# A change to a kernel

A Trainium2 kernel in raw Bass. Each change is traced through the code before it is run; then its result is given, and at the end why.

## The inputs

From the reference program:

~~~python
D_MODEL = 1024
BATCH = 1
SEQ = 256
DEPTH = 2
CHUNK = 64
N_MIXERS = 2
HEAD_SIZE = 64
N_HEADS = D_MODEL // HEAD_SIZE
D_FF = 4 * D_MODEL
CONV_WIDTH = 3
D_DECAY_LORA = 64
D_AAA_LORA = 64
D_MV_LORA = 32
D_GATE_LORA = 160
N_CONV_LAYERS = (DEPTH + 1) // 2
N_RWKV_LAYERS = DEPTH // 2
N_VRES = max(N_RWKV_LAYERS - 1, 0)
N_MOD = 6
NORM_EPS = 1e-6
GN_EPS = 64e-5
Q_BLOCK = 128
HEAD_DIM = 64
A_HEADS = D_MODEL // HEAD_DIM
A_KV_HEADS = 4
IDX_HEADS = 8
IDX_DIM = 64
TOPK_MAX = 256
B_HEADS = D_MODEL // HEAD_DIM
D_FF_2 = 4 * D_MODEL
ROPE_THETA = 10000.0
EPS = 1e-6
N_A = DEPTH // 2
N_B = DEPTH - N_A
A_Q = A_HEADS * HEAD_DIM
A_KV = A_KV_HEADS * HEAD_DIM
A_QI = IDX_HEADS * IDX_DIM
A_IN = A_Q + 2 * A_KV + A_QI + IDX_DIM + IDX_HEADS
A_SPLITS = [A_Q, A_Q + A_KV, A_Q + 2 * A_KV, A_Q + 2 * A_KV + A_QI, A_Q + 2 * A_KV + A_QI + IDX_DIM]
B_QK = B_HEADS * HEAD_DIM
B_KV_IN = 2 * B_QK + B_HEADS
_drawn_inputs = setup_inputs
def setup_inputs(seed=0):
    out = dict(first_inputs(seed))
    for name, value in second_inputs(seed + 1).items():
        if name != "x":
            out[name + "_2"] = value
    return out
def setup_inputs(seed=0):
    import zlib
    import numpy as np
    out = dict(_drawn_inputs(seed))
    spreads = {}
    factors = {'rw_w1': 6.603,
     'rw_w2': 5.769,
     'rw_a0': 2.797,
     'rw_a1': 3.127,
     'rw_a2': 2.884,
     'rw_ln_w': 2.964,
     'rw_ln_b': 4.306,
     'g_kv_2': 29.45,
     'g_attn_b_2': 28.976,
     'g_mlp_2': 4.816,
     'g_final_2': 30.468}
    for name, (base, spread) in spreads.items():
        noise = np.random.default_rng([zlib.crc32(name.encode()), seed]).standard_normal(out[name].shape)
        drawn = base * np.exp(spread * noise) if base else spread * noise
        out[name] = __import__('jax').numpy.asarray(drawn.astype(out[name].dtype))
    for name, factor in factors.items():
        out[name] = (out[name] * factor).astype(out[name].dtype)
    return out
~~~

## The kernel

This version passes the check below. Parts that the changes do not touch are left out, as marked.

~~~python
import itertools
from contextlib import ExitStack
import concourse.bass as bass
import numpy as np
from concourse import mybir
ALU = mybir.AluOpType
ACT = mybir.ActivationFunctionType
F32 = mybir.dt.float32
F32R = mybir.dt.float32r
AX_X = mybir.AxisListType.X
P = 128
SEQ = 256
# ... lines 13 to 19 left out
PAIRS = HEADS // 2
SLOTS = PAIRS // 2
CHUNK = 64
CHUNKS = SEQ // CHUNK
# ... lines 24 to 52 left out
def constant_table():
# ... lines 54 to 81 left out
    tok = np.arange(QT)[None, :, None] * P + i[:, None, None]
# ... lines 83 to 86 left out
def build(nc, A, out):
    with ExitStack() as ctx:
# ... lines 89 to 137 left out
        def c_(name):
            lo, hi = CONST_COLS[name]
            i = max(i for i in range(3) if CONST_AT[i] <= lo)
            return const[i][:, lo - CONST_AT[i]:hi - CONST_AT[i]]
        ident, mean_w, ones_w, head_ones, head_mean, rot_w = (c_(n) for n in ("ident", "mean", "ones", "head_ones", "head_mean", "rot"))
        level_t = c_("level_t").rearrange("p (j q) -> p j q", j=6)
# ... lines 144 to 189 left out
        PACKED = [P, 2, CHUNKS, CHUNK]
        DOUBLE = [P, 2, CHUNKS, 2 * CHUNK]
# ... lines 192 to 202 left out
        v_tok, inv_t, bk_tok = [], [], []
# ... lines 204 to 207 left out
        nb_t, nk_t = ([pair_new(f"{n}{i}", DOUBLE) for i in range(2)] for n in ("nb_t", "nk_t"))
        ar = [scratch_new("ar0", DOUBLE)]
        b_fm, k_fm = (scratch_new(n, PACKED) for n in ("b_fm", "k_fm"))
# ... lines 211 to 213 left out
        n_m = [scratch_new(f"n_m{i}", PACKED) for i in range(2)]
# ... lines 215 to 217 left out
        t1 = at("t1", PACKED, rstd_off)
# ... lines 219 to 249 left out
        acc = [ctx.enter_context(nc.psum_tensor(f"acc{i}", [P, 2, SEQ], F32)) for i in range(4)]
        un_pair = ctx.enter_context(nc.psum_tensor("un", [P, 2, 2, SEQ], F32))
        side_pair = ctx.enter_context(nc.psum_tensor("side", [P, 2, 2, SEQ], F32))
        un = [un_pair[:, i, :, :] for i in range(2)]
# ... lines 254 to 268 left out
        def flat(b):
            return b[:, :, :].rearrange("p a s -> p (a s)")
        def bank4(b):
            return b[:, :, :].rearrange("p a s -> p (a s)").rearrange("p (c q) -> p c q", c=CHUNKS)
# ... lines 273 to 304 left out
        U_RWV = add_dense(A["rw_w_rkv"][0, 2], D)
# ... lines 306 to 330 left out
        BESIDE_SLOT = (U_RWV + 2, U_RWV + 3)
# ... lines 332 to 339 left out
        SLOT_SET = (2, 0, 1, 0)
        SLOT_AR = (0, 1, 2, 0)
# ... lines 342 to 372 left out
        hi_made, lo_made, unit_done, un_free = (sem(n) for n in ("hi_made", "lo_made", "unit_done", "un_free"))
# ... lines 374 to 438 left out
        for j in WKV_LEVELS:
            wkv_prepare += [("t1", j, 0), ("t1", j, 1), ("dx", j, 0), ("dx", j, 1)]
        WKV_CHAIN_AFTER = (0, 1, 1, 5, 6, 8, 11, 12, 14, 16, 18, 20)
        wkv_chain = [(step, c, 0) for c in range(CHUNKS) for step in ("rhs", "u", "sy")]
        WKV_STEPS = []
        for n, step in enumerate(wkv_prepare):
            WKV_STEPS.append(step)
# ... lines 446 to 450 left out
        def late(m, j):
            return joined(m, j)[:, :, 1, :]
        def wkv_steps(slot):
            for step, j, q in WKV_STEPS:
                chain_step = step in ("rhs", "u", "sy")
                if 0 <= slot - chain_step < SLOTS:
                    yield step, slot - chain_step, j, q
        HEAD = (slice(0, HD), slice(HD, P))
        def pair_banks(b, p):
            if b == 0 and p == 1:
                return acc[2], acc[3]
            return (acc[0], acc[1]) if p < (PAIRS_BESIDE if b else A_BESIDE) else (un[0], un[1])
        four_banks = (acc[3], acc[2], acc[3], un[0])
        def two_pairs(b, at_=0):
            return flat(b)[:, at_:at_ + P].rearrange("p (q s) -> p q s", q=2)
        def half_bank(b, at_):
            return flat(b)[:, 2 * P * at_:2 * P * (at_ + 1)].rearrange("p (c q) -> p c q", c=CHUNKS)
# ... lines 468 to 474 left out
        def _(sp):
            def load_unit(u):
                if u >= NSTAGE:
                    sp.wait_ge(lo_made, 2 * (u - NSTAGE + 1))
                if u == BESIDE_SLOT[0] + NSTAGE:
                    sp.wait_ge(sem("y_done"), CHUNKS)
                if u == BESIDE_SLOT[1] + NSTAGE:
# ... lines 482 to 551 left out
        g_done, v_done, gk_done, tok_done, tok_out, inv_ready, lak_ready, chain_input = (
            sem(n) for n in ("g_done", "v_done", "gk_done", "tok_done", "tok_out", "inv_ready", "lak_ready", "chain_input"))
        nm_ready, t1_done, t1_out, dx_done = (sem(n) for n in ("nm_ready", "t1_done", "t1_out", "dx_done"))
# ... lines 555 to 569 left out
        def _(pool):
# ... lines 571 to 573 left out
            def link(ins):
                count[0] += 1
                ins.then_inc(chain, 1)
                pool.wait_ge(chain, count[0])
# ... lines 578 to 589 left out
            def build_bk(s):
# ... lines 591 to 594 left out
                G.tensor_tensor(b_fm[:].rearrange("p q c s -> p (q c s)"), rw_a[:, t, :].rearrange("p q s -> p (q s)"),
# ... lines 596 to 598 left out
            def build_ar(s):
                if s == 2:
                    pool.wait_ge(lo_made, 2 * (BESIDE_SLOT[1] + 1))
# ... lines 602 to 604 left out
                m, nkk, wc = packed(ar[SLOT_AR[s]][:]), in_chunks(rw_kk[:, t, :]), in_chunks(w_cum[:])
                G.tensor_copy(m[:, :, 0:1], nkk[:, :, 0:1])
                G.tensor_tensor(m[:, :, 1:CHUNK], nkk[:, :, 1:CHUNK], wc[:, :, 0:CHUNK - 1], ALU.mult)
                link(G.tensor_tensor(m[:, :, CHUNK:2 * CHUNK], in_chunks(rw_r[:, t, :]), wc, ALU.mult))
# ... lines 609 to 625 left out
                G.tensor_tensor(rw_v[:, t, :], rw_v[:, t, :], g_wkv[:, t, :], ALU.mult).then_inc(bonus_gated, 1)
            def group_add(j):
                pool.wait_ge(scaled, j + 1)
                pool.wait_ge(bonus_gated, j + 1)
                t = slice(*GN_GROUPS[j])
                G.tensor_tensor(rw_k[:, t, :], rw_k[:, t, :], rw_v[:, t, :], ALU.add).then_inc(group_done, 1)
            pool.wait_ge(const_mid_in, 16)
            for s in range(SLOTS):
# ... lines 634 to 647 stand in the diff
                if s >= 2:
                    group_gate(s - 2)
                    group_add(s - 2)
                gate_products(s)
            group_weigh(2)
            group_gate(2)
            group_gate(3)
            group_add(2)
# ... lines 656 to 658 left out
            for r in range(N_ROPE):
# ... lines 660 to 665 left out
                if r in (ROPE_K, ROPE_Q, ROPE_Q + 1):
                    u = U_QA + 1 + r - ROPE_K
                    pool.wait_ge(rope_done, r + 1)
                    pool.wait_ge(lo_made, 2 * u)
                    for s in range(2):
# ... lines 671 to 673 left out
                        ins.then_inc(lo_made, 1)
# ... lines 675 to 683 left out
        def _(act):
            A_ = nc.scalar.activation
            def split_half(u, s):
# ... lines 687 to 694 left out
                if u == U_F:
                    A_(four_of(w_hi[u % 2], half), four_times(stage[u % NSTAGE], half), ACT.Copy).then_inc(hi_made, 1)
                    return
                A_(w_hi[u % 2][:, half, 0:n], stage[u % NSTAGE][:, half, 0:n], ACT.Copy).then_inc(hi_made, 1)
# ... lines 699 to 703 left out
            def link(ins):
                count[0] += 1
                ins.then_inc(chain, 1)
                act.wait_ge(chain, count[0])
# ... lines 708 to 726 left out
            def scale_high(n, a):
                if n in TURNED:
                    act.wait_ge(rms_ready, QT * n + a + 1)
                    A_(x_piece(xs_of(n), a, 1), x_piece(x, a, 1), ACT.Copy, scale=rms[:, a:a + 1]).then_inc(xs_high_made, 1)
# ... lines 731 to 768 left out
            def tiles_high(n, tiles, dst, gain_):
                for t in tiles:
# ... lines 771 to 773 left out
                    elif dst is z_hi:
                        act.wait_ge(h_lo_made, H_BASE[n] + h_lows(n, t if t < 4 else t + 2))
                    A_(dst[:, t, :], raw_tile(t), ACT.Copy, scale=gain_[:, t:t + 1]).then_inc(h_hi_made, 1)
# ... lines 777 to 804 left out
            def norm_split(n, gain_, shift, later=None, between=None):
                base = H_BASE[n]
                for t in range(KT):
# ... lines 808 to 815 left out
                    A_(h_hi[:, t, :], tmp[:, t, :], ACT.Copy).then_inc(h_hi_made, 1)
                if later is not None:
                    split(later)
            def row_copy(r, low, high):
                act.wait_ge(row_done, r + 1)
                A_(gate_rows[r][:, 0:HALF], flat(low), ACT.Copy)
                A_(gate_rows[r][:, HALF:D], flat(high), ACT.Copy).then_inc(row_out, 1)
            def z_split(zc, j):
                act.wait_ge(zf_ready, zf_count(zc))
                A_(z_hi[:, 2 * j:2 * j + 2, :], zf[zc % 2][:], ACT.Copy).then_inc(z_hi_made, 1)
            def evac(u, v, dst, scale=1.0):
                act.wait_ge(unit_done, u + 1)
                A_(dst, un[v % 2][:], ACT.Copy, scale=scale).then_inc(un_free, 1)
            def mlp(m, n_next, gain_next=None):
                u, v, zc = U_MLP[m], V_MLP[m], Z_MLP[m]
                for g in range(GROUPS):
                    for j in range(UPD):
                        uu = u + 2 * UPD * g + j
                        if m == 0:
                            act.wait_ge(unit_done, uu + 1)
                            A_(relu_b[j % 2][:], un[(v + j) % 2][:], ACT.Relu).then_inc(relu_ready, 1)
                        else:
                            act.wait_ge(unit_done, uu + 1)
                            A_(up_sum[j % 2][:], up_pair[j % 2][:, :, 1, :], ACT.Copy).then_inc(low_copied, 1)
# ... lines 840 to 850 left out
                        if g == 0 and m >= 2:
# ... lines 852 to 855 left out
                            elif j == 2:
# ... lines 857 to 862 left out
                    elif n_next in DEFERRED:
# ... lines 864 to 866 left out
            def copy_set(i):
# ... lines 868 to 876 left out
                A_(ada_row[i % 2][:], ada_sums(i)[:, i % 2, :], ACT.Copy).then_inc(ada_copied, 1)
# ... lines 878 to 885 left out
            for j in range(12):
# ... lines 887 to 893 left out
                if j == 9:
                    row_copy(0, acc[0], acc[1])
# ... lines 896 to 899 left out
            def mix_split(m):
                act.wait_ge(mix_ready, m + 1)
                A_(mix_dst[m // KT][:, m % KT, :], mixf[:, m % 4, :], ACT.Copy).then_inc(mix_hi, 1)
# ... lines 903 to 909 left out
            def wkv_build(s):
                if s:
                    act.wait_ge(built, s)
                t = slice(2 * s, 2 * s + 2)
                A_(w_cum[:], rw_c[:, t, :], ACT.Exp, scale=-DECAY).then_inc(exp_ready, 1)
                A_(w_inv[:], rw_c[:, t, :], ACT.Exp, scale=DECAY).then_inc(exp_ready, 1)
            def lora1_outs():
                act.wait_ge(lora1_done, 1)
                A_(lora_tok[:, :, 0:RD], side_row[:, :, 0:RD], ACT.Tanh).then_inc(lora1_out, 1)
                A_(lora_tok[:, :, RD:P], side_row[:, :, RD:P], ACT.Copy).then_inc(lora1_out, 1)
# ... lines 920 to 922 left out
            def lora1_turned_out():
                act.wait_ge(lora1_turned, 1)
                A_(lora_h[:, 0:2, :], stat_ps[:, :, :], ACT.Copy).then_inc(lora1_out, 1)
                A_(lora_h[:, 2, :], misc[:, 0, :], ACT.Copy).then_inc(lora1_out, 1)
            def lora2_outs(half):
                for n in range(4):
# ... lines 929 to 931 left out
                    A_(rw_a[:, t, :], acc[n // 2][:, n % 2, :], ACT.Sigmoid, bias=vecT[:, VEC_A0 + t:VEC_A0 + t + 1]).then_inc(lora2_out, 1)
                    A_(rw_c[:, t, :], acc[2 + n // 2][:, n % 2, :], ACT.Sigmoid, bias=vecT[:, VEC_W0 + t:VEC_W0 + t + 1]).then_inc(lora2_out, 1)
# ... lines 934 to 944 left out
            for j in range(8):
# ... lines 946 to 964 left out
                if j == 7:
# ... lines 966 to 968 left out
                    wkv_build(0)
                    inverse_norms(1)
            evac(U_RWV, V_RKV + 8, rw_v[:, 0:2, :])
            for k in range(4):
                act.wait_ge(lora2_done, 4 + k + 1)
                A_(g_wkv[:, 2 * k:2 * k + 2, :], acc[k][:], ACT.Copy).then_inc(lora2_out, 1)
            split(U_RWV + 2)
            evac(U_RWV + 1, V_RKV + 9, rw_v[:, 2:4, :])
            chunk_ends = rw_c[:].rearrange("p (t two) (c s) -> p two t c s", two=2, c=CHUNKS)[:, :, :, :, CHUNK - 1]
# ... lines 978 to 981 left out
            def cross_operands(s, half):
                if half == 0:
                    act.wait_ge(built, s + 1)
                    if s == 0:
                        act.wait_ge(lo_made, 2 * (BESIDE_SLOT[1] + 1))
                    if s >= 2:
                        act.wait_ge(y_done, CHUNKS * (s - 1))
                A_(ar_crossed[s][HEAD[1 - half]], ar[SLOT_AR[s]][HEAD[half], 1, :, :], ACT.Copy).then_inc(chain_input, 1)
            def value_evac(j, bank):
                act.wait_ge(unit_done, U_RWV + j + 1)
                act.wait_ge(sem("rw_ready"), 2)
                A_(rw_v[:, 2 * j:2 * j + 2, :], bank[:], ACT.Copy).then_inc(un_free, 1)
            def beside_steps(slot, n):
# ... lines 995 to 1005 left out
                if slot < SLOTS and n in CROSSED_AT[min(slot, 1)]:
                    cross_operands(slot, CROSSED_AT[min(slot, 1)].index(n))
            def rw_split(j):
# ... lines 1009 to 1012 left out
                act.wait_ge(y_done, CHUNKS * (SLOTS - 1 if j < 2 else SLOTS))
                A_(z_hi[:, 2 * j:2 * j + 2, :], rw_k[:, 2 * j:2 * j + 2, :], ACT.Copy).then_inc(z_hi_made, 1)
            def group_step(step, j):
                t = slice(*GN_GROUPS[j])
                if step == "high":
                    rw_split(j)
                elif step == "square":
                    act.wait_ge(y_out, CHUNKS * (j + 1))
                    A_(rw_kk[:, t, :], y_wkv[:, t, :], ACT.Square).then_inc(ycsq_ready, 1)
                elif step == "ln":
                    act.wait_ge(gn_var_done, j + 1)
                    link(A_(rw_kk[:, t, :], gn_bank[:, :, :], ACT.Ln, bias=eps_group))
                elif step == "exp":
                    link(A_(rw_kk[:, t, :], rw_kk[:, t, :], ACT.Exp, scale=-0.5))
                elif step == "square_root":
                    A_(rw_r[:, t, :], rw_kk[:, t, :], ACT.Square).then_inc(gv_root, 1)
                else:
                    act.wait_ge(bonus_ready, j + 1)
                    for t in (2 * j, 2 * j + 1):
                        ins = A_(rw_v[:, t, :], rw_v[:, t, :], ACT.Identity, bias=vecT[:, VEC_LNB + t:VEC_LNB + t + 1])
                    ins.then_inc(bonus_shifted, 1)
# ... lines 1034 to 1051 stand in the diff
                    elif step == "u":
                        if 0 < j < CHUNKS - 1:
                            act.wait_ge(state_ready, (CHUNKS - 1) * s + j)
                            for m in range(2):
                                ins = A_(state_kept[:, m, :], state[(j - 1) % 2][:, m, :], ACT.Copy, scale=w_end[:, 2 * s + m, j:j + 1])
                            ins.then_inc(kept_ready, 1)
                        act.wait_ge(u_done, CHUNKS * s + j + 1)
                        A_(wkv_u[:], two_pairs(stat_ps, P), ACT.Copy).then_inc(u_out, 1)
# ... lines 1060 to 1085 left out
            def pair_scale(b, p):
                act.wait_ge(sum_ready, b + p + 1)
                for o in range(2):
                    m = pair_probs[p % 2][:, o, QUERY[0]]
                    ins = A_(m, m, ACT.Copy, scale=pair_stat[p % 2][:, 2, 0, o:o + 1])
                ins.then_inc(p0_ready, 1)
            def pair_turned_out(b, p):
# ... lines 1093 to 1095 left out
                for o in range(2):
                    ins = A_(pair_turned[:, o, :, :], flat((stat_ps, misc)[o])[:, 0:3 * P].rearrange("p (c q) -> p c q", c=3), ACT.Copy)
                ins.then_inc(pt_out, 1)
            def four_high(b, j):
                act.wait_ge(pv_done, b + 2 * j + 2)
                A_(z_hi[:, 2 * j:2 * j + 2, :], four_banks[j][:], ACT.Copy).then_inc(z_hi_made, 1)
            def rope_load(u, v, r, n, scale=1.0):
# ... lines 1103 to 1105 left out
                A_(rope_in[r % 2][:, 0:n, :], un[v % 2][:, 0:n, :], ACT.Copy, scale=scale).then_inc(un_free, 1)
            rope_load(U_KI, V_A, ROPE_KI, 1)
            split(U_KI + 2)
            for j in range(2):
                rope_load(U_QI + j, V_A + 1 + j, ROPE_QI + j, 2)
                if j == 1:
                    act.wait_ge(rope_done, ROPE_KI + 1)
                    A_(ki_fm[HD:P, 0, :], ki_fm[0:HD, 0, :], ACT.Copy).then_inc(ki_copied, 1)
                split(U_QI + j + 2)
            rope_load(U_KA, V_A + 3, ROPE_K, 2)
            def score_relus(qt):
                act.wait_ge(score_done, qt + 1)
                for n in range(IDX_HEADS // 2):
# ... lines 1119 to 1121 left out
                    A_(score_r[n % 2][:, :, 0:KEYS[qt]], acc[n][:, :, 0:KEYS[qt]], ACT.Relu).then_inc(score_relu, 1)
# ... lines 1123 to 1127 left out
            for a in range(QT):
                ins = A_(vA_tok[:, a, :], un[(V_A + 4) % 2][:, a, :], ACT.Copy, scale=rms_both[:, a:a + 1])
# ... lines 1130 to 1137 left out
            for o, src in enumerate(HEAD):
                for to in HEAD:
                    A_(by_tile[to, :, o, :], kA_fm[src, :, :], ACT.Copy).then_inc(kdup_ready, 1)
# ... lines 1141 to 1173 left out
            A_(root_row, flat(acc[0])[:, 0:SEQ], ACT.Copy).then_inc(root_row_out, 1)
# ... lines 1175 to 1179 left out
            def value_out(m):
# ... lines 1181 to 1184 left out
                for a in range(QT):
                    ins = A_(vB_tok[:, a, UC * j:UC * (j + 1)], un[(V_B + m) % 2][:, a, :], ACT.Copy, scale=rms[:, a:a + 1])
                ins.then_inc(un_free, 1)
            for m in range(1, B_BESIDE - 1):
                split(U_F + m + 2)
                if m in (3, 4):
                    for r in range(4):
                        act.wait_ge(f_bcast, m - 2)
                        A_(cum_k[:, 8 * (m - 3) + 2 * r:8 * (m - 3) + 2 * r + 2, :], acc[r][:], ACT.Copy).then_inc(cumk_ready, 1)
# ... lines 1194 to 1220 left out
        def _(dve):
# ... lines 1222 to 1224 left out
            def link(ins):
                count[0] += 1
                ins.then_inc(chain, 1)
                dve.wait_ge(chain, count[0])
            def split_half(u, s):
# ... lines 1230 to 1234 left out
                if u == U_F:
                    V.tensor_tensor(four_of(w_lo[u % 2], half), four_times(stage[u % NSTAGE], half), four_of(w_hi[u % 2], half).bitcast(F32),
                                    ALU.subtract).then_inc(lo_made, 1)
                    return
                V.tensor_tensor(w_lo[u % 2][:, half, 0:n], stage[u % NSTAGE][:, half, 0:n], w_hi[u % 2][:, half, 0:n].bitcast(F32),
                                ALU.subtract).then_inc(lo_made, 1)
# ... lines 1241 to 1450 left out
            V.tensor_copy(vecT[:], flat(un[0])[:, 0:N_VEC]).then_inc(un_free, 1)
# ... lines 1452 to 1496 left out
            for j in range(12):
# ... lines 1498 to 1500 left out
                else:
# ... lines 1502 to 1505 left out
                    V.tensor_tensor(u_pad[:, t0:t0 + 2, 2:PADT], un[(V_CONV + j) % 2][:], tmp[:, t0:t0 + 2, :], ALU.mult).then_inc(un_free, 1)
# ... lines 1507 to 1575 left out
            for j in range(8):
# ... lines 1577 to 1587 left out
                if j == 5:
                    dve.wait_ge(lora2_out, 16)
                    dve.wait_ge(const_mid_in, 16)
                    for t in range(KT):
                        ins = V.tensor_tensor_scan(rw_c[:, t, :], c_("resets"), rw_c[:, t, :], 0.0, ALU.mult, ALU.add)
                    ins.then_inc(cum_ready, 1)
                if j == 6:
                    for k in range(4):
                        dve.wait_ge(ss_done, k + 1)
                        V.tensor_scalar(tmp[:, 2 * k:2 * k + 2, :], acc[k][:], 1e-24, None, ALU.max).then_inc(ss_ready, 1)
# ... lines 1598 to 1602 left out
            first_ar, nkk, wc = ar[0][:].rearrange("p q c s -> p (q c) s"), by_chunk(rw_kk[:, 0:2, :]), by_chunk(w_cum[:])
            V.tensor_tensor(b_fm[:].rearrange("p q c s -> p (q c) s"), by_chunk(rw_a[:, 0:2, :]), by_chunk(w_inv[:]), ALU.mult)
            V.tensor_tensor(k_fm[:].rearrange("p q c s -> p (q c) s"), by_chunk(rw_k[:, 0:2, :]), by_chunk(w_inv[:]), ALU.mult)
            V.tensor_copy(first_ar[:, :, 0:1], nkk[:, :, 0:1])
            V.tensor_tensor(first_ar[:, :, 1:CHUNK], nkk[:, :, 1:CHUNK], wc[:, :, 0:CHUNK - 1], ALU.mult)
            link(V.tensor_tensor(first_ar[:, :, CHUNK:2 * CHUNK], by_chunk(rw_r[:, 0:2, :]), wc, ALU.mult))
# ... lines 1609 to 1611 left out
            dve.wait_ge(lo_made, 2 * (BESIDE_SLOT[0] + 1))
# ... lines 1613 to 1623 left out
            bc4 = lambda m, n: m.unsqueeze(1).to_broadcast([P, n, m.shape[-1]])
# ... lines 1625 to 1629 left out
            def group_step(step, j):
                t = slice(*GN_GROUPS[j])
                s, r = rw_a[:, t, :], rw_kk[:, t, :]
                if step == "low":
                    rw_split(j)
                elif step == "bonus":
                    dve.wait_ge(bonus_done, j + 1)
                    V.tensor_tensor(rw_v[:, t, :], bonus_bank[:, :, :], rw_v[:, t, :], ALU.mult).then_inc(bonus_ready, 1)
                elif step == "add_eps":
                    dve.wait_ge(gv_root, j + 1)
                    V.scalar_tensor_tensor(out=s, in0=gn_bank[:, :, :], scalar=GN_EPS, in1=rw_r[:, t, :], op0=ALU.add, op1=ALU.mult).then_inc(eps_added, 1)
                elif step == "root":
# ... lines 1642 to 1646 left out
            def keep_y(s, c):
                dve.wait_ge(y_done, CHUNKS * s + c + 1)
                cols = slice(CHUNK * c, CHUNK * (c + 1))
                V.tensor_copy(y_wkv[:, 2 * s, cols], two_pairs(misc, P)[:, 0, :])
                for rows, to in zip(HEAD, HEAD[::-1]):
                    ins = V.tensor_copy(y_wkv[to, 2 * s + 1, cols], two_pairs(misc, P)[rows, 1, :])
                ins.then_inc(y_out, 1)
            for slot in range(SLOTS + 1):
                for n, (step, s, j, q) in enumerate(wkv_steps(slot)):
# ... lines 1656 to 1678 stand in the diff
                            k = (CHUNKS - 1) * s + c
                            if c:
                                dve.wait_ge(kept_ready, (CHUNKS - 2) * s + c)
                            dve.wait_ge(s_done, k + 1)
                            for m in range(2):
                                last, new_s = w_end[:, 2 * s + m, c:c + 1], two_pairs(misc)[:, m, :]
                                if c == 0:
# ... lines 1686 to 1692 left out
                    elif step == "u" and j:
# ... lines 1694 to 1712 left out
            def rope(r, n, dst, bank=misc):
                dve.wait_ge(rot_done, r + 1)
                link(V.tensor_tensor(dst, bank[:, 0:n, :], bc4(sin_root, n), ALU.mult))
                dve.wait_ge(cos_done, r + 1)
                V.tensor_tensor(dst, dst, rope_c[:, 0:n, :], ALU.add).then_inc(rope_done, 1)
            def pair_sums(b, p):
# ... lines 1719 to 1721 left out
                for o in range(2):
                    y, lg = flat(pair_banks(b, p)[o]), pair_logit[p % 2][:, o, :]
# ... lines 1724 to 1777 left out
            V.tensor_tensor(sin_root, c_("sin"), flat(acc[0])[:, 0:SEQ], ALU.mult)
            V.tensor_tensor(cos_root, c_("cos"), flat(acc[0])[:, 0:SEQ], ALU.mult).then_inc(tables_made, 1)
# ... lines 1780 to 1794 left out
            def rope_query(j):
                rope(ROPE_Q + j, 2, q_fm[:, 2 * j:2 * j + 2, :], un[(V_A + 5 + j) % 2])
# ... lines 1797 to 1802 left out
            for p in range(PAIRS):
# ... lines 1804 to 1818 left out
                if p == 2:
                    dve.wait_ge(lo_made, 2 * (U_QA + 4))
# ... lines 1821 to 1832 left out
            V.tensor_tensor(f_z[:], un[V_B % 2][:, 0, :], root_row, ALU.mult).then_inc(un_free, 1)
# ... lines 1834 to 1844 left out
            def query_key_out(m):
                dve.wait_ge(unit_done, U_F + m + 1)
                dve.wait_ge(un_free, freed(V_B + m - 1))
                y, r = un[(V_B + m) % 2][:], bc4(root_row, 2)
# ... lines 1849 to 1882 left out
        def _(pe):
# ... lines 1884 to 1891 left out
            def unit(u, bank, xs, ready=None, tokens=False, first=True, last=True, kts=range(KT)):
                xh, xl = xs
                wh, wl = w_hi[u % 2], w_lo[u % 2]
                for kt in kts:
                    if kt % (KT // 2) == 0:
                        pe.wait_ge(lo_made, 2 * u + kt // (KT // 2) + 1)
# ... lines 1898 to 1909 left out
            def up_unit(u, pair, ready=None):
                wh, wl = w_hi[u % 2], w_lo[u % 2]
                for kt in range(KT):
                    if kt % (KT // 2) == 0:
                        pe.wait_ge(lo_made, 2 * u + kt // (KT // 2) + 1)
# ... lines 1915 to 1923 left out
            def wide_unit(u, j, ready=None, first=True, last=True, blocks=range(QT), rows=range(KT // 2)):
                h, k = j // 2, j % 2
                wh, wl = w_hi_wide[u % 2], w_lo_wide[u % 2]
                for a in blocks:
                    y, q = flat(acc[2 * h + a]), slice(P * a, P * a + P)
                    for i in rows:
                        kt = KT // 2 * k + i
                        if a == 0:
                            if i % 2 == 0:
                                pe.wait_ge(lo_made, 2 * u + i // 2 + 1)
# ... lines 1934 to 2051 left out
            def mlp(m, n):
                u, v, zc = U_MLP[m], V_MLP[m], Z_MLP[m]
                for g in range(GROUPS):
                    for j in range(UPD):
                        ready = h_ready(n) if g == 0 and j == 0 else None
                        if m == 0:
                            free_bank(v + UPD * g + j)
                            unit(u + 2 * UPD * g + j, un[(v + j) % 2], (h_hi, h_lo), ready)
# ... lines 2060 to 2080 left out
            flat0 = flat(un[0])
# ... lines 2082 to 2089 left out
            unread(un[(V_CONV + 1) % 2], 5)
            for j in range(12):
                free_bank(V_CONV + j)
                unit(U_CONV_IN + j, un[(V_CONV + j) % 2], (h_hi, h_lo), h_ready(N_CONV) if j == 0 else None)
                ada_piece(S_CONV + j)
                if j == 9:
                    pe.wait_ge(ada_added, 3)
                    row_of_columns(0, mods[0][:, 16:24], acc[0], acc[1])
# ... lines 2098 to 2129 left out
            def lora2_products(half):
# ... lines 2131 to 2135 left out
                for n in range(4):
                    t = 4 * half + n
                    MM(acc[n // 2][:, n % 2, :], lora_a2[RD:RD + RA, P * t:P * t + P], lora_h[RD:RD + RA, 0, :], start=True, stop=True)
                    ins = MM(acc[2 + n // 2][:, n % 2, :], lora_w2[0:RD, P * t:P * t + P], lora_h[0:RD, 0, :], start=True, stop=True)
# ... lines 2140 to 2147 left out
            for j in range(10):
# ... lines 2149 to 2151 left out
                unit(U_RWK + j, un[(V_RKV + j) % 2], ((h_hi, h_lo), (z_hi, z_lo), (h_hi, h_lo))[j // 4],
# ... lines 2153 to 2157 left out
                if j == 6:
                    pe.wait_ge(lora2_out, 16)
                    pe.wait_ge(const_mid_in, 16)
                    for k in range(4):
                        pe.wait_ge(kksq_ready, k + 1)
                        for m in range(2):
                            ins = MM(acc[k][:, m, :], head_ones, tmp[:, 2 * k + m, :], start=True, stop=True)
                        ins.then_inc(ss_done, 1)
                if j == 8:
                    for t in range(KT):
                        if t % 2 == 0:
                            pe.wait_ge(ss_ready, t // 2 + 1)
                        MM(acc[t // 2][:, t % 2, :], lora_g2a[:, P * t:P * t + P], lora_h[:, 1, :], start=(t % 2 == 0), stop=False, skip_group_check=True)
                    for t in (0, 2, 4, 6, 1, 3, 5, 7):
                        rows = slice(32 * (t // 2), 32 * (t // 2) + 32)
                        ins = MM(acc[t // 2][:, t % 2, :], lora_g2b[rows, t % 2, :], lora_h[rows, 2, :], start=False, stop=True, skip_group_check=True)
# ... lines 2174 to 2186 left out
            def group_step(step, j):
                if step == "bonus":
                    if j < 2:
                        pe.wait_ge(tok_out, 4 * (j + 2) + 4)
# ... lines 2191 to 2196 left out
                if j < 2:
                    pe.wait_ge(tok_out, 4 * (j + 2) + 3)
# ... lines 2199 to 2209 left out
            def by_head(out_, lhs, rhs, start=True, stop=True, cross=False):
                for rows, to in zip(HEAD, HEAD[::-1] if cross else HEAD):
                    ins = MM(out_[to], lhs[rows], rhs[rows], start=start, stop=stop, skip_group_check=True)
                return ins
            def last_of_y(i, c):
                for m in range(2):
                    ins = by_head(two_pairs(misc, P)[:, m, :], wkv_u[:, m, :], nb_t[i][:, m, c, CHUNK:2 * CHUNK], start=False)
                ins.then_inc(y_done, 1)
            for slot in range(SLOTS + 1):
                for n, (step, s, j, q) in enumerate(wkv_steps(slot)):
                    i, k_, r_ = s % 2, SLOT_SET[s], SLOT_AR[s]
                    if step in ("gram", "tok", "t1", "dx"):
                        xt, xn = inv_t[k_][:, q, :, :], inv_x[:, q, :, :]
                    if step == "gram":
# ... lines 2224 to 2246 stand in the diff
                            ins.then_inc(gk_done, 1)
                    elif step == "tok":
                        if q == 0:
                            pe.wait_ge(tok_out, 4 * s + 2)
                        for c in range(CHUNKS):
                            for m in range(2):
                                ins = by_head(half_bank(un[m], q)[:, c, :], (b_fm, k_fm)[q][:, m, c, :], eye, cross=m == 1)
                        if q:
                            ins.then_inc(tok_done, 1)
                    elif step == "t1":
                        pe.wait_ge(inv_ready, 12 * s + 2 * (j - 1) + q + 1)
                        if j > 1:
                            pe.wait_ge(nm_ready, 8 * s + 2 * (j - 2) + q + 1)
                        for c in range(CHUNKS):
# ... lines 2261 to 2271 stand in the diff
                        before = state[(c - 1) % 2]
                        ar_of = (ar[r_][:, 0, c, :], ar_crossed[s][:, c, :])
                        rhs_, u_, s_, y_ = two_pairs(stat_ps), two_pairs(stat_ps, P), two_pairs(misc), two_pairs(misc, P)
                        if step == "rhs":
# ... lines 2276 to 2282 stand in the diff
                            if c:
                                pe.wait_ge(state_ready, (CHUNKS - 1) * s + c)
                                if c == 1:
                                    pe.wait_ge(chain_input, 3 + 2 * s + 2)
                                for m in range(2):
                                    ins = by_head(rhs_[:, m, :], ar_of[m][:, 0:CHUNK], before[:, m, :], start=False)
                            ins.then_inc(rhs_done, 1)
                            if c:
                                last_of_y(i, c - 1)
                        elif step == "u":
                            pe.wait_ge(rhs_out, k + 1)
                            for m in range(2):
                                ins = by_head(u_[:, m, :], inv_t[k_][:, m, c, :], wkv_rhs[:, m, :])
                            ins.then_inc(u_done, 1)
                        else:
                            if k:
                                pe.wait_ge(y_out, k)
                            if c < CHUNKS - 1:
                                for m in range(2):
                                    by_head(s_[:, m, :], bk_tok[k_][:, m, 1, c, :], v_tok[k_][:, m, c, :], start=(m == 0), stop=False)
                            for m in range(2):
                                by_head(y_[:, m, :], v_tok[k_][:, m, c, :], nk_t[i][:, m, c, CHUNK:2 * CHUNK],
                                        start=(m == 0 and c == CHUNKS - 1), stop=False)
                                if c:
                                    by_head(y_[:, m, :], before[:, m, :], ar_of[m][:, CHUNK:2 * CHUNK], start=False, stop=False)
                            pe.wait_ge(u_out, k + 1)
                            if c < CHUNKS - 1:
                                for m in range(2):
                                    ins = by_head(s_[:, m, :], bk_tok[k_][:, m, 0, c, :], wkv_u[:, m, :], start=False)
# ... lines 2312 to 2318 left out
                    if slot == SLOTS:
# ... lines 2320 to 2330 left out
            unread(un[V_MLP[1] % 2], 2)
# ... lines 2332 to 2339 left out
            def pair_products(b, p, q_, k_):
                if p and (b or p > 1):
                    pe.wait_ge(logits_read, b + p)
                for qt in range(QT):
                    for o, rows in enumerate(HEAD):
                        ins = MM(flat(pair_banks(b, p)[o])[:, QUERY[qt]], q_[rows, P * qt:P * qt + P], k_[rows, 0:KEYS[qt]], start=True, stop=True)
                ins.then_inc(qk_done, 1)
            def pair_turns(b, p):
# ... lines 2348 to 2351 left out
                for o in range(2):
                    for n in range(PACK // P):
                        ins = nc.tensor.transpose(flat((stat_ps, misc)[o])[:, P * n:P * n + P], pair_probs[p % 2][:, o, P * n:P * n + P], ident)
# ... lines 2355 to 2370 left out
            def a_unit(k, tokens=False):
# ... lines 2372 to 2374 left out
                unit(U_KI + k, un[(V_A + k) % 2], h_tiles, tokens=tokens)
            def index_scores(qt):
# ... lines 2377 to 2381 left out
                for h in range(IDX_HEADS):
                    lo = HD * (h % 2)
                    ins = MM(acc[2 * (h // 4) + h % 2][:, h // 2 % 2, 0:KEYS[qt]], qi_fm[lo:lo + HD, h // 2, P * qt:P * qt + P],
                             ki_fm[lo:lo + HD, 0, 0:KEYS[qt]], start=True, stop=True)
                ins.then_inc(score_done, 1)
            def a_half(k, n, tokens=False):
# ... lines 2388 to 2391 left out
                unit(U_KI + k, un[(V_A + k) % 2], h_tiles, tokens=tokens, kts=HALVES[n])
            def rot_query(j):
                v = V_A + 5 + j
                pe.wait_ge(un_free, freed(v))
                MM(un[v % 2][:], rot_w, rope_in[(ROPE_Q + j) % 2][:], start=True, stop=True).then_inc(rot_done, 1)
# ... lines 2397 to 2401 left out
            pe.wait_ge(lo_made, 2 * U_KI + 2)
            wh, wl = w_hi[U_KI % 2], w_lo[U_KI % 2]
            bank = un[V_A % 2]
# ... lines 2405 to 2471 left out
            def b_unit(m, kts=range(KT)):
# ... lines 2473 to 2476 left out
                unit(U_F + m, un[(V_B + m) % 2], (z_hi, z_lo) if m <= UPD else h_tiles, other, tokens=tokens, kts=kts)
# ... lines 2478 to 2492 left out
            pe.wait_ge(lo_made, 2 * U_F + 2)
# ... lines 2494 to 2561 left out
~~~

## The check

Each version is built for the chip and then run in the instruction-level simulator with its race detector on. The run must end, and the outputs must be finite and agree with the reference within bounds. A version can fail by a data race, a semaphore race, a deadlock, NaN or inf, wrong values, a read of memory that it has not written, or a refusal by the build. The simulator fills memory that was never written with NaN and refuses most reads of bytes that still belong to an earlier tile.

## Change 1, to the kernel above

~~~diff
--- before.py
+++ after.py
@@ -634,14 +634,14 @@
                 for j in WKV_LEVELS[1:]:
                     for q in range(2):
                         if j == 2:
-                            pool.wait_ge(inv_ready, 12 * s + q + 1)
+                            pool.wait_ge(tok_out, 4 * s + 2)
                         else:
                             pool.wait_ge(t1_done, 10 * s + 2 * (j - 3) + q + 1)
                         G.tensor_tensor(n_m[(j - 1) % 2][:, q, :, :], nb_t[s % 2][:, q, :, 0:CHUNK],
                                         level_t[:, j, :].unsqueeze(1).to_broadcast([P, CHUNKS, CHUNK]), ALU.mult).then_inc(nm_ready, 1)
-                    if j == (2 if s else 4) and s + 1 < SLOTS:
+                    if j == (3 if s else 4) and s + 1 < SLOTS:
                         build_bk(s + 1)
-                    if j == (3 if s else 5) and s + 1 < SLOTS:
+                    if j == (4 if s else 5) and s + 1 < SLOTS:
                         build_ar(s + 1)
                     if j == 4 and s >= 2:
                         group_weigh(s - 2)
@@ -1034,18 +1034,23 @@
             for slot in range(SLOTS + 1):
                 for n, (step, s, j, q) in enumerate(wkv_steps(slot)):
                     if step == "gram":
-                        act.wait_ge(v_done, s + 1)
-                        act.wait_ge(lo_made, 2 * (BESIDE_SLOT[0] + 1))
-                        A_(v_tok[SLOT_SET[s]][:, q, :, :], half_bank(un[q], 1), ACT.Copy).then_inc(tok_out, 1)
-                    elif step == "tok":
-                        if q == 1 and s + 1 < SLOTS:
-                            wkv_build(s + 1)
+                        if q == 0:
+                            act.wait_ge(v_done, s + 1)
+                            act.wait_ge(lo_made, 2 * (BESIDE_SLOT[0] + 1))
+                            for m in range(2):
+                                A_(v_tok[SLOT_SET[s]][:, m, :, :], half_bank(un[m], 1), ACT.Copy)
+                            act.wait_ge(g_done, s + 1)
+                        else:
+                            act.wait_ge(lak_ready, 3 * s + 1)
+                        A_(nb_t[s % 2][:, 1 - q, :, 0:CHUNK], bank4(acc[1 - q])[:, :, 0:CHUNK], ACT.Copy).then_inc(tok_out, 1)
                     elif step == "t1":
                         act.wait_ge(t1_done, 10 * s + 2 * (j - 1) + q + 1)
                         A_(t1[:, q, :, :], half_bank(acc[q], 0), ACT.Copy).then_inc(t1_out, 1)
                         if j == 1:
                             act.wait_ge(tok_done, s + 1)
                             A_(bk_tok[SLOT_SET[s]][:, q, :, :, :].rearrange("p b c s -> p (b c s)"), flat(un[q]), ACT.Copy).then_inc(tok_out, 1)
+                            if q == 1 and s + 1 < SLOTS:
+                                wkv_build(s + 1)
                     elif step == "rhs":
                         act.wait_ge(rhs_done, CHUNKS * s + j + 1)
                         A_(wkv_rhs[:], two_pairs(stat_ps), ACT.Copy).then_inc(rhs_out, 1)
@@ -1656,23 +1661,31 @@
                     xt, xn = inv_t[SLOT_SET[s]][:, q, :, :], inv_x[:, q, :, :]
                     if step == "gram":
                         dve.wait_ge(g_done, s + 1)
+                        if q:
+                            dve.wait_ge(tok_out, 4 * s + 1)
                         raw_n = acc[q][:, :, :].rearrange("p a s -> p (a s)").rearrange("p (c q) -> p c q", c=CHUNKS)
                         V.tensor_tensor(xt, raw_n[:, :, 0:CHUNK], bc4(level_t[:, 0, :], CHUNKS), ALU.mult)
-                        link(V.tensor_tensor(n_m[0][:, q, :, :], raw_n[:, :, 0:CHUNK], bc4(level_t[:, 1, :], CHUNKS), ALU.mult))
+                        ins = V.tensor_tensor(n_m[0][:, q, :, :], raw_n[:, :, 0:CHUNK], bc4(level_t[:, 1, :], CHUNKS), ALU.mult)
+                        if q == 0:
+                            ins.then_inc(lak_ready, 1)
+                            dve.wait_ge(lak_ready, 3 * s + 1)
+                        else:
+                            link(ins)
                         V.tensor_tensor(xt, xt, bc4(eye, CHUNKS), ALU.add)
-                        link(V.tensor_tensor(nb_t[s % 2][:, q, :, :], raw_n, bc4(c_("masks"), CHUNKS), ALU.mult))
+                        dve.wait_ge(tok_out, 4 * s + 2)
+                        link(V.tensor_tensor(nb_t[s % 2][:, q, :, CHUNK:2 * CHUNK], raw_n[:, :, CHUNK:2 * CHUNK], bc4(c_("masks")[:, CHUNK:2 * CHUNK], CHUNKS), ALU.mult))
                         V.transpose(in_line(xn), in_line(xt)).then_inc(inv_ready, 1)
-                    elif step == "tok":
-                        dve.wait_ge(gk_done, s + 1)
-                        V.tensor_tensor(nk_t[s % 2][:, q, :, :], bank4(acc[2 + q]), bc4(c_("masks"), CHUNKS), ALU.mult).then_inc(lak_ready, 1)
                     elif step == "dx":
                         dve.wait_ge(dx_done, 10 * s + 2 * (j - 1) + q + 1)
                         x_ = late(in_line(xt), j)
-                        ins = V.tensor_tensor(x_, late(flat(acc[2 + q])[:, 2 * P:4 * P], j), x_, ALU.add)
+                        ins = V.tensor_tensor(x_, late(flat(acc[q if j == 1 else 2 + q])[:, 2 * P:4 * P], j), x_, ALU.add)
                         if j < WKV_LEVELS[-1]:
                             link(ins)
                             ins = V.transpose(in_line(xn), in_line(xt))
                         ins.then_inc(inv_ready, 1)
+                        if j == 1:
+                            dve.wait_ge(gk_done, s + 1)
+                            V.tensor_tensor(nk_t[s % 2][:, q, :, :], bank4(acc[2 + q]), bc4(c_("masks"), CHUNKS), ALU.mult).then_inc(lak_ready, 1)
                     elif step == "sy":
                         c = j
                         if c < CHUNKS - 1:
@@ -2224,23 +2237,22 @@
                         if q == 0:
                             pe.wait_ge(built, s + 1)
                             pe.wait_ge(const_mid_in, 16)
-                            if s:
-                                pe.wait_ge(t1_out, 10 * s)
                             pe.wait_ge(tok_out, 4 * s)
                             if s == SLOTS - 1:
                                 pe.wait_ge(eps_added, s - 2)
                                 pe.wait_ge(bonus_ready, s - 2)
-                            for c in range(CHUNKS):
-                                for m in range(2):
-                                    ins = by_head(bank4(acc[m])[:, c, :], b_fm[:, m, c, :], ar[r_][:, m, c, :], cross=m == 1)
-                            ins.then_inc(g_done, 1)
                             v = rw_v[:, 2 * s:2 * s + 2, :].rearrange("p m (c s) -> p m c s", c=CHUNKS)
                             for c in range(CHUNKS):
                                 for m in range(2):
                                     ins = by_head(half_bank(un[m], 1)[:, c, :], v[:, m, c, :], eye_centered, cross=m == 1)
                             ins.then_inc(v_done, 1)
+                            if s:
+                                pe.wait_ge(inv_ready, 12 * s)
+                            for c in range(CHUNKS):
+                                for m in range(2):
+                                    ins = by_head(bank4(acc[m])[:, c, :], b_fm[:, m, c, :], ar[r_][:, m, c, :], cross=m == 1)
+                            ins.then_inc(g_done, 1)
                         else:
-                            pe.wait_ge(inv_ready, 12 * s)
                             for c in range(CHUNKS):
                                 for m in range(2):
                                     ins = by_head(bank4(acc[2 + m])[:, c, :], k_fm[:, m, c, :], ar[r_][:, m, c, :], cross=m == 1)
@@ -2261,11 +2273,11 @@
                             ins = by_head(half_bank(acc[q], 0)[:, c, :], n_m[(j - 1) % 2][:, q, c, :], xn[:, c, :])
                         ins.then_inc(t1_done, 1)
                     elif step == "dx":
-                        if j == 1:
-                            pe.wait_ge(lak_ready, 2 * s + q + 1)
+                        if j == 2:
+                            pe.wait_ge(lak_ready, 3 * s + q + 2)
                         pe.wait_ge(t1_out, 10 * s + 2 * (j - 1) + q + 1)
                         for c in range(CHUNKS):
-                            ins = by_head(late(half_bank(acc[2 + q], 1)[:, c, :], j), t1[:, q, c, :], late(xt[:, c, :], j))
+                            ins = by_head(late(half_bank(acc[q if j == 1 else 2 + q], 1)[:, c, :], j), t1[:, q, c, :], late(xt[:, c, :], j))
                         ins.then_inc(dx_done, 1)
                     else:
                         c, k = j, CHUNKS * s + j
@@ -2276,7 +2288,7 @@
                             if c == 0:
                                 pe.wait_ge(inv_ready, 12 * s + 12)
                                 pe.wait_ge(tok_out, 4 * s + 4)
-                                pe.wait_ge(lak_ready, 2 * s + 2)
+                                pe.wait_ge(lak_ready, 3 * s + 3)
                                 pe.wait_ge(un_free, freed(V_RKV + 11))
                             for m in range(2):
                                 ins = by_head(rhs_[:, m, :], nk_t[i][:, m, c, 0:CHUNK], v_tok[k_][:, m, c, :], start=(m == 0), stop=(c == 0))
~~~

### Trace

1. The hunks, in order.
 - Pool, 634: the j=2 gate becomes `tok_out` 4s+2 (was `inv_ready` 12s+q+1). `build_bk` and `build_ar` move one level later for s≥1.
 - ACT, 1034: gram q=0 copies both `v_tok` halves, waits `g_done`, and copies `acc[1]` into `nb_t[:,1,:,0:64]`. q=1 waits `lak_ready` 3s+1 and copies `acc[0]`. `wkv_build(s+1)` moves to t1 j=1 q=1.
 - DVE, 1656: gram q=0 increments `lak_ready`. Only `nb_t` columns 64:128 are masked there. dx j=1 reads `acc[q]`. The `nk_t` write moves after dx j=1.
 - PE, 2224: v products go before g products. The wait on `t1_out` 10s goes, and `inv_ready` 12s moves ahead of g.
 - PE, 2261: dx j=1 writes `acc[q]` second half. The `lak_ready` wait moves to j=2.
 - PE, 2276: the chain waits `lak_ready` 3s+3.

2. Counts. `tok_out` gets gram q=0, gram q=1 and two from t1 j=1, still 4 per s, all from ACT in FIFO order. The unchanged waits 4s, 4s+2, 4s+4 and `4 * (j + 2) + 3` keep their meaning. `lak_ready` gets 3s+1 at gram q=0, then 3s+2 and 3s+3 at dx j=1, all from DVE. For s=0 the values are 1,2,3; for s=3 they are 10,11,12. `inv_ready` stays at 2+10=12 per slot. No printed wait retains the old factor 2, and each of these semaphores has one incrementing engine, so no wait can be met by a rival increment.

3. Can DVE and ACT read one PSUM bank together in gram? DVE q=0 reads `acc[0]` twice while ACT reads `acc[1]`. ACT q=1 reads `acc[0]` only after `lak_ready` 3s+1, carried by the second DVE read. DVE then adds eye in SBUF and does `dve.wait_ge(tok_out, 4 * s + 2)` before rereading `acc[0]`. DVE q=1 touches `acc[1]` after 4s+1, already reached. The Trainium skill makes even read against read on one bank and quadrant a collision; these waits separate all of them.

4. Does that handshake deadlock? DVE q=0 needs ACT q=1; ACT q=1 needs only DVE's earlier increment. `WKV_CHAIN_AFTER` begins 0,1,1, so rhs of s-1, c=0 appears to sit between the two grams. ACT there waits `rhs_done`. PE's rhs waits `inv_ready` 12(s-1)+12, `tok_out` 4(s-1)+4, `lak_ready` 3(s-1)+3, all from the finished slot, and `un_free`. None asks DVE to pass gram q=0 of slot s. For s=1 this is 12, 4, 3. `last_of_y` is skipped at c=0. The u and sy steps come after q=1. Most of the body of `beside_steps` and the calls of `group_step` are left out, so a group step placed between the two grams cannot be inspected.

5. Same-engine hazards on DVE. `link` is gone from the q=0 `n_m` write, yet `xt` is rewritten next. The self-wait `dve.wait_ge(lak_ready, 3 * s + 1)` replaces it; q=1 keeps `link`. The transpose reads `xt` after `link` on the `nb_t` write, a later instruction than the add. The read-after-write warning is met.

6. Who reads `nb_t` columns 0:64, now unmasked? Pool multiplies them by `level_t[:, j]`. PE's printed readers use `CHUNK:2 * CHUNK`, and rhs uses `nk_t`. DVE already forms level 1 from raw values times `level_t[:, 1, :]`, so the scheme agrees provided `masks` is 1 on levels 2 to 5; the table lines are left out. Pool's wait 4s+2 covers ACT's writes for both q. DVE writes the disjoint columns meanwhile.

7. Overwriting `n_m[1]` at j=2: its last reader is PE t1 j=4 of slot s-1. Pool's `tok_out` 4s+2 follows ACT q=1, which follows DVE gram q=0, which follows `g_done`, which PE issues after `inv_ready` 12s. The chain holds. `nb_t[s % 2]` from s-2 is covered too: Pool's reads fed `nm_ready`, which PE waited on, and PE's chain reads precede `g_done`.

8. v products now come first. They write `un[m]` second half; for s=1 and 2 the last reader is ACT's `bk_tok` copy of s-1, closed by `tok_out` 4s. For s=3 the waits on `eps_added` 1 and `bonus_ready` 1 still stand before them. Their input `rw_v`: for s=1, evacuated on ACT before the slot loop, hence before `tok_out` 4. For s=2 and 3, PE waited `freed(V_RKV + 11)` at slot 1's rhs. For s=0 the waits ahead of v are unchanged. The un-incremented `v_tok` copies precede the `tok_out` increment on ACT, a strict FIFO per the Trainium skill's PSUM page. PE's tok wait 4s+2 therefore protects the source bank, and the chain's 4s+4 the destination.

9. Dropping `t1_out` 10s: g overwrites `acc[0:2]`, read by ACT as t1. PE waited `t1_out` 10(s-1)+8+q+1, reaching 10s, at dx j=5, earlier in its own queue. The new DVE reads of `acc[q]` at dx j=1 end before `inv_ready` 12s. gk writes `acc[2:4]` after that same wait, which follows both the s-1 dx reads and `nk_t` reads. This closes.

10. dx j=1 in `acc[q]`. t1 occupies columns 0:256, dx columns 256:512. PE dx waits `t1_out`, so ACT has left the bank. PE t1 j=2 waits `inv_ready` 12s+2+q+1, signalled after DVE's add has read it. t1 j=1 itself waits `inv_ready` 12s+q+1, signalled after DVE read `acc[q]` and after `tok_out` 4s+2. A start flag clears bits, not data, and t1 has been copied out. PE and DVE choose the bank by the same expression and the same late half.

11. dx j=2 writes `acc[2+q]`, which `nk_t` must have read first. `3 * s + q + 2` is 3s+2 for q=0 and 3s+3 for q=1, exactly the matching increment. DVE's `gk_done` comes from PE gram q=1, before any t1, so there is no cycle.

12. Moved builds. ACT's Exp for s+1 now needs `t1_done` 10s+2 and `tok_done`, both produced before PE needs any level-3 `n_m`. Pool enters `build_bk` after level 3 at s≥1, after level 4 at s=0. If it waits for that Exp, ACT reaches it without Pool's level 4. `build_ar` at level 4 precedes level 5 and the next gram's `built` wait. `wkv_build` still waits `built` s+1 before overwriting `w_cum`. Inner waits of the two builds are left out.

13. Legality: ACT copies PSUM to SBUF, Pool touches SBUF only, and DVE's mask slice is 64 wide against a 64-wide output. No new buffer is added.

14. Every printed access is ordered. The riskiest new one is ACT's read of `acc[0]` beside DVE's reads, closed by `lak_ready` 3s+1 and `tok_out` 4s+2. What remains is the unseen placement of beside steps against the new DVE and ACT handshake, and the mask tables. The forecast is a pass.

Verdict before the run: it passes the check (chance of passing: 86 in 100).

### Result

The version passed the check. It also gave the right result on a Trainium2 chip.

## Why change 1 passed

A near version failed with a data race:

~~~text
PsumBankConflict: PSUM bank conflict (core 0): DVE READ(acc0) and the earlier Activation READ(acc0) both use PSUM bank 0, partitions 0-31, and nothing orders them: the earlier instruction is Activation instruction #311 and engine DVE is only synchronized with Activation instructions through #305.
Prior Instruction I-1571 : ACT Activation wait:S[g_done]>=1 out=[dt.float32@nb_t0_133_set:[[1024, 128], [128, 4], [1, 64]]] in=[dt.float32@acc0_set:[[512, 128], [128, 4], [1, 64]], 0, 1, 0] func=ActivationFunctionType.Copy  update:S[tok_out]++1
[cut]
~~~

From that version to this one (the hunks that bear on the fault; 3 others are left out):

~~~diff
--- before.py
+++ after.py
@@ -1041,5 +1041,7 @@
                                 A_(v_tok[SLOT_SET[s]][:, m, :, :], half_bank(un[m], 1), ACT.Copy)
                             act.wait_ge(g_done, s + 1)
-                        A_(nb_t[s % 2][:, q, :, 0:CHUNK], bank4(acc[q])[:, :, 0:CHUNK], ACT.Copy).then_inc(tok_out, 1)
+                        else:
+                            act.wait_ge(lak_ready, 3 * s + 1)
+                        A_(nb_t[s % 2][:, 1 - q, :, 0:CHUNK], bank4(acc[1 - q])[:, :, 0:CHUNK], ACT.Copy).then_inc(tok_out, 1)
                     elif step == "t1":
                         act.wait_ge(t1_done, 10 * s + 2 * (j - 1) + q + 1)
@@ -1660,8 +1662,16 @@
                     if step == "gram":
                         dve.wait_ge(g_done, s + 1)
+                        if q:
+                            dve.wait_ge(tok_out, 4 * s + 1)
                         raw_n = acc[q][:, :, :].rearrange("p a s -> p (a s)").rearrange("p (c q) -> p c q", c=CHUNKS)
                         V.tensor_tensor(xt, raw_n[:, :, 0:CHUNK], bc4(level_t[:, 0, :], CHUNKS), ALU.mult)
-                        link(V.tensor_tensor(n_m[0][:, q, :, :], raw_n[:, :, 0:CHUNK], bc4(level_t[:, 1, :], CHUNKS), ALU.mult))
+                        ins = V.tensor_tensor(n_m[0][:, q, :, :], raw_n[:, :, 0:CHUNK], bc4(level_t[:, 1, :], CHUNKS), ALU.mult)
+                        if q == 0:
+                            ins.then_inc(lak_ready, 1)
+                            dve.wait_ge(lak_ready, 3 * s + 1)
+                        else:
+                            link(ins)
                         V.tensor_tensor(xt, xt, bc4(eye, CHUNKS), ALU.add)
+                        dve.wait_ge(tok_out, 4 * s + 2)
                         link(V.tensor_tensor(nb_t[s % 2][:, q, :, CHUNK:2 * CHUNK], raw_n[:, :, CHUNK:2 * CHUNK], bc4(c_("masks")[:, CHUNK:2 * CHUNK], CHUNKS), ALU.mult))
                         V.transpose(in_line(xn), in_line(xt)).then_inc(inv_ready, 1)
~~~

The closest break is the gram step, where DVE and ACT both read `acc[0]` and `acc[1]` once PE signals `g_done`.

In the near version ACT copied `bank4(acc[q])` right after `act.wait_ge(g_done, s + 1)`. DVE waited only for `g_done` before reading the same `acc[q]`. The message names ACT instruction I-1571, waiting `g_done` and writing `nb_t0` from `acc0`, against a DVE read of `acc0`. DVE was synchronized only through ACT instruction #305, short of #311. Which DVE read it was is not printed; the first read after `g_done` is likely.

This version crosses the banks. ACT takes `bank4(acc[1 - q])`, so at q=0 it reads `acc[1]` while DVE reads `acc[0]`. ACT goes to `acc[0]` only after `act.wait_ge(lak_ready, 3 * s + 1)`, raised by DVE's second read of `acc[0]`. DVE returns to `acc[0]` only after `dve.wait_ge(tok_out, 4 * s + 2)`, and enters `acc[1]` only after `dve.wait_ge(tok_out, 4 * s + 1)`.

The rule that two engines may not use one PSUM bank and quadrant together, reads included, comes from the message and from the Trainium skill's PSUM page.

The trace in hindsight. The forecast was right. Step 3 decided it: it found the shared reads of `acc[0]` and `acc[1]` and closed each with its wait. Step 4 showed that this handshake has no cycle, and steps 9 to 11 closed the reuse of `acc[q]` and the `lak_ready` values 3s+2 and 3s+3. Step 4 left the body of `beside_steps` open, step 6 the `masks` table, and step 12 the inner waits of the two builds. The pass and the right result on the chip show no failure from any of these; they do not print the left-out lines.

To carry over. When a second compute engine is given a copy out of a PSUM bank that another engine already reads, check that every pair of their reads on that bank is ordered by a semaphore in each direction it alternates, since a common producer wait orders neither. Then recount every wait on a semaphore that gained an increment.
